# A change to a kernel

A Trainium2 kernel in raw Bass. Each change is traced through the code before it is run; then its result is given, and at the end why.

## The inputs

From the reference program:

~~~python
D_MODEL = 2048
BATCH = 1
SEQ = 256
DEPTH = 1
CHUNK = 64
MIX_WIDTH = D_MODEL
CONV_CH = MIX_WIDTH // 2
SSM_CH = MIX_WIDTH - CONV_CH
CONV_WIDTH = 31
SSM_GROUP_WIDTH = 16
SSM_GROUPS = SSM_CH // SSM_GROUP_WIDTH
SSM_STATE = 64
IN_COLS = 2 * CONV_CH + 2 * SSM_CH
N_GROUPS = 4
EXPERTS_PER_GROUP = 8
TOP_K = 2
D_EXPERT = 512
EPS = 1e-6
kernel_name = 'hymba_conformer_s5_hmoe_trunk'
~~~

The reference program's inputs, by name, type and shape:

~~~text
x: float32 [1, 256, 2048]
c: float32 [1, 2048]
w_ada: float32 [1, 2048, 12288]
b_ada: float32 [1, 12288]
norm1_g: float32 [1, 2048]
w_in: float32 [1, 2048, 4096]
conv_w: float32 [1, 31, 1024]
conv_b: float32 [1, 1024]
conv_ln_g: float32 [1, 1024]
conv_ln_b: float32 [1, 1024]
ssm_a_re: float32 [1, 64, 64]
ssm_a_im: float32 [1, 64, 64]
ssm_b_re: float32 [1, 64, 64, 16]
ssm_b_im: float32 [1, 64, 64, 16]
ssm_c_re: float32 [1, 64, 16, 64]
ssm_c_im: float32 [1, 64, 16, 64]
ssm_d: float32 [1, 1024]
ssm_log_dt: float32 [1, 64]
out_norm_conv_g: float32 [1, 1024]
out_norm_ssm_g: float32 [1, 1024]
w_out: float32 [1, 2048, 2048]
norm2_g: float32 [1, 2048]
router_group_w: float32 [1, 2048, 4]
router_group_b: float32 [1, 4]
router_expert_w: float32 [1, 4, 2048, 8]
router_expert_b: float32 [1, 4, 8]
exp_w_gate: float32 [1, 4, 8, 2048, 512]
exp_w_up: float32 [1, 4, 8, 2048, 512]
exp_w_down: float32 [1, 4, 8, 512, 2048]
final_norm_g: float32 [2048]
~~~

## The kernel

This version passes the check below. Parts that the changes do not touch are left out, as marked.

~~~python
import math
from contextlib import ExitStack
import concourse.bass as bass
from concourse import mybir
ALU = mybir.AluOpType
ACT = mybir.ActivationFunctionType
AX = mybir.AxisListType
F32 = mybir.dt.float32
I32 = mybir.dt.int32
U32 = mybir.dt.uint32
P = 128
D = 2048
T = 256
TT = T // P
KD = D // P
CH = 1024
CT_ = CH // P
TAPS = 31
PAD = TAPS - 1
G, HG, S = 64, 16, 64
PAIRS = G // 2
QUADS = PAIRS // 4
HALF = T // 2
NG, NE, F = 4, 8, 512
EXP = NG * NE
SLOTS = 64
BE = 4
NB = EXP // BE
JOBS = (T // SLOTS) * NB
N = 512
EPS = 1e-6
MAGIC = 1.5 * 2.0 ** 23
TWO_PI_DOWN = 6.283185
PI_DOWN = 3.1415925
# ... lines 35 to 37 left out
RING = 12
UNIT = 2048
A_UNITS, B_UNITS, C_UNITS, D_UNITS = 36, 92, 16, 48
SCALE, CHUNK_0, SHIFT = 0, 16, 20
def ring_use(n):
    if n < A_UNITS:
        if CHUNK_0 <= n < SHIFT:
            return 8 + n - CHUNK_0, 0
        n = n - 4 if n >= SHIFT else n
        return n % 8, n // 8
    r, s = divmod(n - A_UNITS, RING)
    return s, r + (4 if s < 8 else 1)
def turn(n):
    if CHUNK_0 <= n < SHIFT:
        return n + KD
    return n - 4 if SHIFT <= n < A_UNITS else n
D_BASE = A_UNITS + B_UNITS + C_UNITS
JOB_ORDER = [(stage, pr, u, x) for pr in range(2) for stage in range(2) for u in range(4) for x in range(2)] + \
    [(2, pr, u, x) for pr in range(2) for u in range(4) for x in range(2)]
STEPS = [(pr, stage, u) for pr in range(2) for stage in range(2) for u in range(4)]
D_USES = [13 if s < 8 else 10 for s in range(RING)]
CHUNKS = [(2048, "u"), (1024, "gate"), (0, "value"), (1536, "gate"), (512, "value"), (2560, "u"),
          (3072, "out_gate"), (3584, "out_gate")]
FIRST_TILE = [0, 0, 0, 4, 4, 4, 0, 4]
U_CHUNKS, VALUE_CHUNKS = (0, 5), (2, 4)
ADA_PARTS = [2, 3, 4, 5]
DRIVE_AT = [4, 5, 7, 8, 24, 26, 28, 30]
READ_AT = [7, 8, 10, 11, 28, 30, 32, 34]
SUM_AT = [25, 27, 29]
SIDE_STEPS = 35
def side_jobs(g):
    return [("drive", q) for q in range(QUADS) if DRIVE_AT[q] == g] + \
        [("read", q) for q in range(QUADS) if READ_AT[q] == g] + \
        [("sum", n) for n in range(3) if SUM_AT[n] == g]
def tile_stored(q):
    return 2 * U_CHUNKS[q // 4] + (q % 4) // 2 + 1
def trunk(nc, a, out):
    ctx = ExitStack()
    with ctx:
        def sb(name, shape, dt=F32):
            return ctx.enter_context(nc.sbuf_tensor(name, shape, dt))
        def sem(name):
            return ctx.enter_context(nc.semaphore(name))
        ring = sb("ring", [P, RING, UNIT])
        KB = 256
        arena = sb("arena", [P, 122 * KB])
        def at(kb, words, parts=P):
            o = int(kb * KB)
            return arena[0:parts, o:o + words]
# ... lines 87 to 114 left out
        gtmp = at(90, 4 * KB).rearrange("p (b n) -> p b n", b=2)
        xT = at(16, 16 * KB).rearrange("p (k t) -> p k t", k=KD)
        x1p = at(32, 16 * KB).rearrange("p (t k q) -> p t k q", t=TT, k=KD)
        acc = x1
        yexp = [at(kb, 8 * KB).rearrange("p (n c) -> p n c", n=4) for kb in (48, 4)]
# ... lines 120 to 122 left out
        onehot = at(0, 2 * KB).rearrange("p (x s) -> p x s", x=TT * BE)
        pick = at(62, 2 * KB).rearrange("p (t s) -> p t s", t=TT)
        wpick = at(64, 2 * KB).rearrange("p (t s) -> p t s", t=TT)
        junk = at(2, 2 * KB)
# ... lines 127 to 134 left out
        g2 = sb("g2", [P, KD])
        mod = sb("mod", [P, 6, KD])
        bada = sb("bada", [P, 4, KD])
        own = sb("own", [P, 32])
# ... lines 139 to 158 left out
        def small(shape, dt_=F32, parts=P):
            words = math.prod(shape)
            v = arena[0:parts, place[0]:place[0] + words]
            place[0] += words
            if dt_ != F32:
                v = v.bitcast(dt_)
            if len(shape) == 2:
                v = v.rearrange("p (a b) -> p a b", a=shape[0])
            if len(shape) == 3:
                v = v.rearrange("p (a b c) -> p a b c", a=shape[0], b=shape[1])
            return v
        before = small([P])
# ... lines 171 to 202 left out
        ps = ctx.enter_context(nc.psum_tensor("ps", [P, 8, N], F32))
        ab_dram = nc.dram_tensor("scale_shift_scratch", [2, D], F32, kind="Internal").ap()
        gate_dram = nc.dram_tensor("gate_scratch", [2, D], F32, kind="Internal").ap()
# ... lines 206 to 316 left out
        wpicks_ready = sem("weighted_picks_ready")
        gathered = sem("tokens_gathered")
        tok_even = sem("tokens_even_stored")
        tok_odd = sem("tokens_odd_stored")
        picks_turned = sem("picks_turned")
        scatter_ready = sem("scatter_ready")
# ... lines 323 to 343 left out
        def col(v):
            return v.rearrange("(p k) -> p k", k=KD)
        B_LIST, PART_END = [], []
        ada = 0
        for g in range(4, 32):
            if g > 4:
                B_LIST.append((g, "in", g // 4, g % 4))
            for _ in range(3 if g < 20 and g % 2 else 2):
                B_LIST.append((g, "ada", ada // KD, ada % KD))
                ada += 1
# ... lines 354 to 358 left out
        C_ORDER = [(n, q) for n in range(3) for q in (0, 1)] + [(n, q) for n in range(3) for q in (2, 3)] \
            + [(3, q) for q in range(4)]
        OUT_BANKS = [(0, 1), (4, 5), (2, 3), (0, 1)]
# ... lines 362 to 368 left out
            def start(n, s, dst, src):
                if s in last_user:
                    sp.wait_ge(consumed, turn(last_user[s]) + 1)
                last_user[s] = n
                sp.dma_start(dst, src).then_inc(landed[s], 16)
            def w_in_unit(n, chunk, k):
                s, _u = ring_use(n)
                c0 = CHUNKS[chunk][0]
                start(n, s, ring[:, s, :].rearrange("p (k n) -> p k n", k=4), w_in[:, 4 * k:4 * k + 4, c0:c0 + N])
# ... lines 378 to 404 left out
            def job_units(j, e0):
                for m, (stage, pr, u, x) in enumerate(JOB_ORDER):
                    s = m % RING
                    e = e0 + (2 * pr + x)
                    sp.wait_ge(consumed, j * D_UNITS + (D_BASE + m - RING + 1))
                    if stage < 2:
                        w = (w_gate, w_up)[stage]
                        src = w[bass.ds(e, 1), :, u * UNIT:(u + 1) * UNIT].rearrange("e p n -> (e p) n")
                    else:
                        src = w_down[bass.ds(e, 1), u * P:(u + 1) * P, :].rearrange("e p n -> (e p) n")
                    sp.dma_start(ring[:, s, :], src).then_inc(landed[s], 16)
# ... lines 416 to 430 left out
        def _(pe):
            mm = nc.tensor.matmul
            def tr(dst, src, k):
                return nc.tensor.transpose(dst, src, ident[0:k, 0:k])
            def ada_unit(n, bank, k):
                s, u = ring_use(n)
                pe.wait_ge(landed[s], 16 * (u + 1))
                for j in range(4):
                    last = mm(ps[32 * j:32 * j + 32, bank, :], ccol[:, k:k + 1].to_broadcast([P, 32]), ring[:, s, j * N:(j + 1) * N],
                              start=(k == 0), stop=(k == KD - 1), skip_group_check=True)
                return last
            def turn_x(b):
                for k in (2 * b, 2 * b + 1):
                    for t in range(TT):
                        pe.wait_ge(x_normed, t + 1)
                        if b >= 4:
                            pe.wait_ge(x_stored, b - 3)
                        o = (k % 2) * T + t * P
                        last = tr(ps[:, 4 + b % 4, o:o + P], xr[:, t, k:D:KD], P)
                last.then_inc(x_turned, 1)
            def chunk_unit(n, it, u):
                s, use = ring_use(n)
                pe.wait_ge(landed[s], 16 * (use + 1))
                for kk in range(4):
# ... lines 455 to 459 left out
                    for j in range(4):
                        if k == 0 and it > 0 and j % 2 == 0:
                            pe.wait_ge(chunk_stored, 2 * it - 1 + j // 2)
                        last = mm(ps[:, j // 2, (j % 2) * T:(j % 2 + 1) * T],
                                  ring[:, s, kk * N + j * P:kk * N + (j + 1) * P], hT[:, k, :],
                                  start=(k == 0 and j % 2 == 0), stop=(k == KD - 1), skip_group_check=True)
                return last
            pe.wait_ge(c_silu, 1)
# ... lines 468 to 527 left out
            for i in range(4):
                s, _u = ring_use(CHUNK_0 + i)
                for j in range(4):
                    k = 4 * i + j
                    last = mm(ps[32 * j:32 * j + 32, 3, :], mod[:, 0, k:k + 1].to_broadcast([P, 32]),
                              ring[:, s, j * N:(j + 1) * N], start=(i == 0), stop=(i == 3), skip_group_check=True)
                last.then_inc(consumed, 1)
            pe.drain().then_inc(shift_rows, 1)
            pe.wait_ge(shift_rows_kept, 1)
            for j in range(4):
                last = mm(ps[:, 3, j:j + 1], modrow[:, j * P:(j + 1) * P], thirty_second, start=True, stop=True)
            last.then_inc(shift_columns, 1)
            def channel_sum(n):
                pe.wait_ge(sum_consts, 1)
                pe.wait_ge(reduced, n + 1)
                if n < 3:
                    pe.wait_ge(side_stored, sum(g < SUM_AT[n] for g in READ_AT))
                    if n:
                        pe.wait_ge(sum_kept, n)
                else:
                    pe.wait_ge(drive_read, QUADS)
                mm(ps[:, 3 if n < 3 else 7, 0:T], mean_w, csum, start=True, stop=True).then_inc(sums, 1)
            def side(g):
                for job, q in side_jobs(g):
                    if job == "drive":
# ... lines 553 to 556 left out
                        for c in range(2):
                            for r in range(4):
                                rr = slice(32 * r, 32 * r + 32)
                                last = mm(ps[:, 4 + r, c * T:(c + 1) * T], driveT[rr, c, q, :], uT[rr, q, :],
                                          start=True, stop=True)
                        last.then_inc(drive_done, 1)
                    elif job == "read":
# ... lines 564 to 569 left out
                        b = q % 2
                        mm(ps[:, 3, 0:T], skip[:, :], uT[:, q, :], start=True, stop=False, skip_group_check=True)
                        for c, w, x in ((0, 0, 0), (0, 1, 1), (1, 0, 1), (1, 1, 0)):
                            for r in range(4):
                                last = mm(ps[32 * r:32 * r + 32, 3, 0:T], readT[:, c, q, 32 * r:32 * r + 32],
                                          rot[:, b, w, r, x * T:(x + 1) * T], start=False,
                                          stop=(c == 1 and w == 1), skip_group_check=True)
                        last.then_inc(side_done, 1)
                    else:
                        channel_sum(q)
            for g in range(4, 32):
                for m, (step, kind, i, k) in enumerate(B_LIST):
# ... lines 582 to 588 left out
                    else:
                        if k == 0 and i:
                            pe.wait_ge(ada_copied, i)
                        if k == 0 and i == 0:
                            pe.wait_ge(shift_ready, 1)
                        ada_unit(n, 2, k).then_inc(consumed, 1)
# ... lines 595 to 598 left out
            def out_units(ms):
                for m in ms:
# ... lines 601 to 613 left out
                    for kk in range(4):
                        for t in range(TT):
                            if m == 12 and kk == 0:
                                pe.wait_ge(x1_ready, t + 1)
                            first = q == 0 and kk == 0
                            end = q == 3 and kk == 3
                            last = mm(ps[:, OUT_BANKS[c][t], :], src[:, k0 + kk, t * P:(t + 1) * P],
                                      ring[:, s, kk * N:(kk + 1) * N], start=first, stop=end, skip_group_check=True)
                    last.then_inc(consumed, 1)
                    if q == 3:
# ... lines 624 to 637 left out
            def logits(n):
                for k in range(4 * n, 4 * n + 4):
                    if k < 14:
                        pe.wait_ge(x1_kept, k // 2 + 1)
                    else:
                        pe.wait_ge(x1_last_kept, 1)
                    last = mm(ps[0:NG + EXP, 4, 0:T], wr[:, k, :], x1T[:, k, :], start=(k == 0), stop=(k == KD - 1),
                              skip_group_check=True)
                return last
            out_units([0])
            side(33)
            out_units([1])
            side(34)
            out_units([2, 3])
            channel_sum(3)
            out_units([4])
            pe.wait_ge(ab_landed, 16)
            tr(ps[:, 6, 0:2 * KD], ab_rows, 2 * KD).then_inc(ab_turned, 1)
            out_units(range(5, 10))
            turn_x1(0)
            out_units([10, 11])
            turn_x1(1)
            out_units([12, 13])
            turn_x1(2)
            pe.wait_ge(weights_ready, 1)
            pe.wait_ge(token_consts, 1)
            mm(ps[:, 5, 0:NG + EXP], ones, wrbs, start=True, stop=True).then_inc(lbias_done, 1)
            logits(0)
            logits(1)
            out_units([14, 15])
            logits(2)
            turn_x1(3)
            logits(3).then_inc(logits_done, 1)
            pe.wait_ge(logits_biased, 1)
            for t in range(TT):
                last = tr(ps[:, 1, t * 64:t * 64 + NG + EXP], lgT[:, t * P:(t + 1) * P], NG + EXP)
            last.then_inc(logits_turned, 1)
            pe.wait_ge(sel_ready, 1)
            mm(ps[:, 2, 0:EXP], before, sel[:, 0, 2, :], start=True, stop=True)
            mm(ps[:, 2, EXP:2 * EXP], before, sel[:, 1, 2, :], start=True, stop=False)
            mm(ps[:, 2, EXP:2 * EXP], ones, sel[:, 0, 2, :], start=False, stop=True)
            mm(ps[:, 2, 2 * EXP:3 * EXP], ones, sel[:, 0, 2, :], start=True, stop=False)
            mm(ps[:, 2, 2 * EXP:3 * EXP], ones, sel[:, 1, 2, :], start=False, stop=True).then_inc(rank_done, 1)
            def gather(j, i):
                if i == 0:
                    pe.wait_ge(picks_ready, j + 1)
                for k in (2 * i, 2 * i + 1):
                    if k >= 2:
                        pe.wait_ge((tok_even, tok_odd)[k % 2], j * 8 + k // 2)
                    for t in range(TT):
                        last = mm(ps[:, 6 + k % 2, 0:T], x1p[:, t, k, :], pick[:, t, :], start=(t == 0), stop=(t == 1))
                    last.then_inc(gathered, 1)
            def weights(j, m):
                for x in range(2):
                    s = (m + x) % RING
                    pe.wait_ge(landed[s], j * 64 + 16 * (D_USES[s] + (m + x) // RING + 1))
            def gate_up(j, i):
                pr, stage, u = STEPS[i]
                if pr == 0 and stage == 0:
                    pe.wait_ge(tok_even, j * 8 + 2 * u + 2)
                    pe.wait_ge(tok_odd, j * 8 + 2 * u + 2)
                if pr == 1 and u == 0:
                    if stage == 0:
                        pe.wait_ge(gate_silu, j * 2 + 1)
                    else:
                        pe.wait_ge(hidden_ready, j * 2 + 1)
                weights(j, 2 * i)
                for kk in range(4):
                    for x in range(2):
                        s = (2 * i + x) % RING
                        k = 4 * u + kk
                        slot = (2 * pr + x) * SLOTS
                        last = mm(ps[64 * x:64 * x + 64, stage, :], xT[:, k, slot:slot + SLOTS],
                                  ring[:, s, kk * N:(kk + 1) * N], start=(k == 0),
                                  stop=(k == KD - 1), skip_group_check=True)
                        if kk == 3:
                            last.then_inc(consumed, 1)
                if u == 3:
                    pe.drain().then_inc((gate_done, up_done)[stage], 1)
            def turn_hidden(j, pr):
                pe.wait_ge(hidden_ready, j * 2 + pr + 1)
                for i in range(4):
                    last = tr(ps[:, 2 - 2 * pr, i * P:(i + 1) * P], hid[:, i * P:(i + 1) * P], P)
                last.then_inc(hidden_turned, 1)
            def turn_picks(j):
                pe.wait_ge(wpicks_ready, j + 1)
                for p2 in range(2):
                    for t in range(TT):
                        last = tr(ps[:, 6 + p2, t * P:(t + 1) * P], wpick[:, t, p2 * P:(p2 + 1) * P], P)
                last.then_inc(picks_turned, 1)
            def down(j, pr, u):
                if u == 0:
                    pe.wait_ge(hidden_stored, j * 2 + pr + 1)
                m = 32 + 8 * pr + 2 * u
                weights(j, m)
                for n in range(4):
                    if u == 0 and pr == 1:
                        pe.wait_ge(down_stored, j * 8 + n + 1)
                    for x in range(2):
                        half = slice(64 * x, 64 * x + 64)
                        last = mm(ps[half, 2 + n, :], hidT[pr][:, u, half],
                                  ring[:, (m + x) % RING, n * N:(n + 1) * N], start=(u == 0), stop=(u == 3),
                                  skip_group_check=True)
                        if n == 3:
                            last.then_inc(consumed, 1)
                    if u == 3:
                        pe.drain().then_inc(down_done, 1)
            def combine(j, m):
                n, t = divmod(m, 2)
                if m == 0:
                    pe.wait_ge(down_stored, j * 8 + 8)
                    pe.wait_ge(scatter_ready, j + 1)
                    pe.wait_ge(tok_even, j * 8 + 16)
                    pe.wait_ge(tok_odd, j * 8 + 16)
                if m >= 2:
                    pe.wait_ge(added, j * 8 + m - 1)
                for pr in range(2):
                    last = mm(ps[:, 6 + t, :], wpickT[:, pr, t * P:(t + 1) * P], yexp[pr][:, n, :],
                              start=(pr == 0), stop=(pr == 1))
                last.then_inc(combined, 1)
            def combine_last(j, i):
                pr, m = divmod(i, 8)
                n, t = divmod(m, 2) if pr == 0 else (m % 4, m // 4)
                if i == 0:
                    pe.wait_ge(scatter_ready, j + 1)
                if pr == 0 and t == 0 or pr == 1 and t == 0:
                    pe.wait_ge(down_stored, j * 8 + 4 * pr + n + 1)
                if i >= 2:
                    pe.wait_ge(added, j * 8 + i - 1)
                mm(ps[:, 6 + i % 2, :], wpickT[:, pr, t * P:(t + 1) * P], yexp[pr][:, n, :],
                   start=True, stop=True).then_inc(combined, 1)
            def job(j):
                for i in range(8):
                    down(j, i // 4, i % 4)
                    if i == 0:
                        turn_hidden(j, 1)
                        pe.wait_ge(scatter_ready, j + 1)
                    gather(j + 1, i)
                for i in range(16):
                    gate_up(j + 1, i)
                    if i < 8:
                        combine(j, i)
                    if i == 8:
                        turn_hidden(j + 1, 0)
                    if i == 9:
                        pe.wait_ge(added, j * 8 + 8)
                        turn_picks(j + 1)
            pe.wait_ge(x1_permuted, 8)
            gather(0, 0)
            gather(0, 1)
            for i in range(16):
                if i < 3:
                    gather(0, 2 * i + 2)
                    gather(0, 2 * i + 3)
                gate_up(0, i)
                if i == 8:
                    turn_hidden(0, 0)
                if i == 9:
                    turn_picks(0)
            with pe.Fori(0, NB - 1) as j:
                job(j)
            pe.wait_ge(jobs_ready, 1)
            j_last = pe.value_load(job_last[0:1, 0:1], min_val=NB - 1, max_val=JOBS - 1)
            with pe.If(j_last > NB - 1):
                with pe.Fori(NB - 1, j_last) as j:
                    job(j)
            for i in range(8):
                down(j_last, i // 4, i % 4)
                if i == 0:
                    turn_hidden(j_last, 1)
                for m in {4: range(0, 3), 5: range(3, 6), 6: range(6, 8)}.get(i, ()):
                    combine_last(j_last, m)
            for m in range(8, 16):
                combine_last(j_last, m)
        @block.scalar
        def _(act):
            A = nc.scalar.activation
            for dst, src in (
                (ldt[:, :], a["ssm_log_dt"][0].rearrange("(r g) -> r g", g=2)),
                (prm[:, 0, :], a["ssm_a_re"][0].rearrange("(r g) s -> r (g s)", g=2)),
                (prm[:, 1, :], a["ssm_a_im"][0].rearrange("(r g) s -> r (g s)", g=2)),
            ):
                act.dma_start(dst, src).then_inc(setup_landed, 16)
            act.wait_ge(c_landed, 16)
            A(ccol[:, :], ccol[:, :], ACT.Silu).then_inc(c_silu, 1)
            for dst, src in (
                (bst[:, 0, :], a["ssm_b_re"][0].rearrange("(r g) s h -> r (g s h)", g=2)),
                (bst[:, 1, :], a["ssm_b_im"][0].rearrange("(r g) s h -> r (g s h)", g=2)),
                (cwst[0:16, :], a["conv_w"][0, 0:16, :]),
                (cwst[16:TAPS, :], a["conv_w"][0, 16:TAPS, :]),
                (cwst[TAPS:TAPS + 1, :], a["conv_b"]),
                (vst[0:8, :], a["conv_ln_g"][0].rearrange("(c p) -> c p", p=P)),
                (vst[8:16, :], a["conv_ln_b"][0].rearrange("(c p) -> c p", p=P)),
                (vst[16:24, :], a["out_norm_conv_g"][0].rearrange("(c p) -> c p", p=P)),
                (vst[24:32, :], a["out_norm_ssm_g"][0].rearrange("(c p) -> c p", p=P)),
                (vst[32:40, :], a["ssm_d"][0].rearrange("(c p) -> c p", p=P)),
            ):
# ... lines 835 to 871 left out
            act.wait_ge(angle_ready, 2)
            A(prm[:, 8, :], prm[:, 9, :], ACT.Sin, scale=-1.0, bias=halfpi[0:32, :]).then_inc(angle_ready, 1)
            def ada_copy(n):
                act.wait_ge(ada_done, n + 3)
                if n:
                    act.wait_ge(columns_ready, n)
                nc.scalar.copy(modrow[:, :], ps[:, 2, :]).then_inc(ada_copied, 1)
            act.wait_ge(phase_ready, 1)
            for b in range(8):
# ... lines 881 to 883 left out
                nc.scalar.copy(dst, ps[:, 4 + b % 4, :]).then_inc(bc_stored, 1)
            A(sinT, cosT, ACT.Sin, scale=TWO_PI_DOWN).then_inc(table_sin, 1)
            A(rot128[:, 1, :], rot128[:, 0, :], ACT.Sin, scale=TWO_PI_DOWN).then_inc(table_sin, 1)
            act.wait_ge(table_sin, 2)
            A(cosT, cosT, ACT.Abs).then_inc(table_abs, 1)
            A(rot128[:, 0, :], rot128[:, 0, :], ACT.Abs).then_inc(table_abs, 1)
            act.wait_ge(table_abs, 2)
            A(cosT, cosT, ACT.Sin, scale=-TWO_PI_DOWN, bias=halfpi[:, :]).then_inc(tables_ready, 1)
            A(rot128[:, 0, :], rot128[:, 0, :], ACT.Sin, scale=-TWO_PI_DOWN, bias=halfpi[:, :]).then_inc(tables_ready, 1)
            act.wait_ge(wr_staged, 1)
            nc.scalar.copy(wr, wr_early).then_inc(wr_ready, 1)
# ... lines 895 to 900 left out
            KIND = {"u": (ACT.Copy, uT), "gate": (ACT.Sigmoid, zT[:, :, PAD:]), "value": (ACT.Copy, vals),
                    "out_gate": (ACT.Sigmoid, sgT)}
            for g in range(SIDE_STEPS):
                it, u = divmod(g, 4)
                if u == 3 and it < 8:
                    act.wait_ge(chunk_done, it + 1)
                    func, dst = KIND[CHUNKS[it][1]]
# ... lines 908 to 911 left out
                    if it == 0:
                        act.wait_ge(shift_kept, 1)
                        for c in range(4):
                            ins = A(uT[:, c, :], ps[:, c // 2, (c % 2) * T:(c % 2 + 1) * T], ACT.Identity,
                                    bias=chunk_shift[:, c:c + 1])
                            if c % 2:
# ... lines 918 to 938 left out
                if g == SUM_AT[1] + 1:
                    act.wait_ge(scaled, 1)
                    for c in range(CT_):
                        A(conv[:, c, :], conv[:, c, :], ACT.Silu, scale=vT[:, 0, c:c + 1],
                          bias=vT[:, 1, c:c + 1]).then_inc(swished, 1)
                    act.wait_ge(swished, CT_)
                    A(sq, conv, ACT.Square).then_inc(squares, 1)
                if g == 14:
                    act.wait_ge(parts_ready, 1)
                    act.dma_start(col(gate_dram[0]), mod[:, 2, :]).then_inc(gate_stored, 16)
                if g == 26:
                    act.wait_ge(parts_ready, 3)
                    for i, part in enumerate((4, 3)):
                        act.dma_start(col(ab_dram[i]), mod[:, part, :]).then_inc(ab_stored, 16)
                if g == 30:
                    act.wait_ge(ab_stored, 32)
# ... lines 955 to 963 left out
            act.wait_ge(parts_ready, 4)
            act.dma_start(col(gate_dram[1]), mod[:, 5, :]).then_inc(gate_stored, 16)
            def turned(n, h):
                act.wait_ge(x1_turned, 2 * n + h + 1)
                nc.scalar.copy(x1T[:, 4 * n + 2 * h:4 * n + 2 * h + 2, :].rearrange("p k t -> p (k t)"),
                               ps[:, 6 + h, :]).then_inc(x1_kept, 1)
            def square_x1(c):
                for t in range(TT):
                    n = 2 * c + t
                    act.wait_ge(x1_ready, n + 1)
                    if n:
                        act.wait_ge(x1_squares, n)
                    A(x1sq, x1[:, t, c * N:(c + 1) * N], ACT.Square,
                      accum_out=ss[:, t * 4 + c:t * 4 + c + 1]).then_inc(x1_squares, 1)
            def permute_x1(c):
                if c == 0:
                    act.wait_ge(sums, 4)
                for t in range(TT):
                    nc.scalar.copy(x1p[:, t, :, 32 * c:32 * c + 32],
                                   x1[:, t, c * N:(c + 1) * N].rearrange("p (q k) -> p k q", k=KD)).then_inc(x1_permuted, 1)
            square_x1(0)
            permute_x1(0)
            square_x1(1)
            permute_x1(1)
            for c in range(3):
                for h in range(2):
                    turned(c, h)
                if c == 0:
                    square_x1(2)
                    permute_x1(2)
            square_x1(3)
            turned(3, 0)
            act.wait_ge(n2_var, 1)
            A(rstd[:, 2:4], rstd[:, 0:2], ACT.Sqrt).then_inc(n2_root, 1)
            permute_x1(3)
            act.wait_ge(logits_done, 1)
            nc.scalar.copy(lgT[:, :], ps[0:NG + EXP, 4, 0:T]).then_inc(logits_biased, 1)
            act.wait_ge(exp_in, 1)
            A(rt[:, :, 0:4], rt[:, :, 0:4], ACT.Exp).then_inc(exp_done, 1)
            act.wait_ge(exp_in, 2)
            A(rt[:, :, 6:7], rt[:, :, 5:6], ACT.Exp).then_inc(exp_done, 1)
            act.wait_ge(gate_stored, 32)
            act.dma_start(gate2, gate_dram[1:2, :].to_broadcast([P, D])).then_inc(gate2_landed, 16)
            act.dma_start(fgain, a["final_norm_g"].rearrange("(o d) -> o d", o=1).to_broadcast([P, D])).then_inc(gain_landed, 16)
            def odd_tokens(j, k):
                act.wait_ge(gathered, j * KD + k + 1)
                A(xT[:, k, :], ps[:, 7, 0:T], ACT.Identity, scale=mod[:, 4, k:k + 1],
                  bias=mod[:, 3, k:k + 1]).then_inc(tok_odd, 1)
            def gate_silus(j, pr):
                act.wait_ge(gate_done, j * 2 + pr + 1)
                A(silu, ps[:, 0, :], ACT.Silu).then_inc(gate_silu, 1)
            def store_hidden(j, pr):
                act.wait_ge(hidden_turned, j * 2 + pr + 1)
                nc.scalar.copy(hidT[pr].rearrange("p j s -> p (j s)"), ps[:, 2 - 2 * pr, :]).then_inc(hidden_stored, 1)
            def job(j):
                store_hidden(j, 1)
                for k in range(1, KD, 2):
                    odd_tokens(j + 1, k)
                gate_silus(j + 1, 0)
                store_hidden(j + 1, 0)
                gate_silus(j + 1, 1)
            for k in range(1, KD, 2):
                odd_tokens(0, k)
            gate_silus(0, 0)
            store_hidden(0, 0)
            gate_silus(0, 1)
            with act.Fori(0, NB - 1) as j:
                job(j)
            act.wait_ge(jobs_ready, 1)
            j_last = act.value_load(job_last[0:1, 0:1], min_val=NB - 1, max_val=JOBS - 1)
            with act.If(j_last > NB - 1):
                with act.Fori(NB - 1, j_last) as j:
                    job(j)
            store_hidden(j_last, 1)
            def final_root(t):
                act.wait_ge(fin_var, t + 1)
                A(rstd[:, 2 + t:3 + t], rstd[:, t:t + 1], ACT.Sqrt).then_inc(fin_root, 1)
            for i in range(8):
                t, n = divmod(i, 4)
                act.wait_ge(added, j_last * 8 + 8 + i + 1)
                if i:
                    act.wait_ge(fin_sq, i)
                A(junk, acc[:, t, n * N:(n + 1) * N], ACT.Square, accum_out=ss[:, t * 4 + n:t * 4 + n + 1]).then_inc(fin_sq, 1)
                if i == 5:
                    final_root(0)
            final_root(1)
        @block.gpsimd
        def _(pool):
            gp_ = nc.gpsimd
            n = [0]
            def link(ins):
                n[0] += 1
                ins.then_inc(pool_order, 1)
                pool.wait_ge(pool_order, n[0])
            link(gp_.memset(ident[:, :], 0.0))
            link(gp_.affine_select(out=ident[:, :], in_=ident[:, :], compare_op=ALU.not_equal, fill=1.0, base=0,
                                   pattern=[[-1, P]], channel_multiplier=1))
            link(gp_.iota(iota_i, pattern=[[1, P]], base=0, channel_multiplier=0))
            link(gp_.iota(part_i, pattern=[[0, 1]], base=0, channel_multiplier=1))
            link(gp_.memset(halfpi[:, :], math.pi / 2))
            link(gp_.memset(thirty_second, 1.0 / 32))
            gp_.memset(eps[:, :], EPS).then_inc(consts_ready, 1)
            gp_.memset(at(114, 8 * KB), 0.0).then_inc(blocks_zero, 1)
            def diagonal(q):
                if q:
                    pool.wait_ge(side_done, q)
                gp_.tensor_scalar(skip[:, :], ident[:, :], vT[:, 4, q:q + 1], None, ALU.mult).then_inc(skip_ready, 1)
            def columns(n):
# ... lines 1072 to 1075 left out
                while w > 1:
                    link(gp_.tensor_tensor(row[:, 0:w, :], row[:, 0:w, :], row[:, w:2 * w, :], ALU.add))
                    w //= 2
                part = mod[:, ADA_PARTS[n], :]
                gp_.tensor_tensor(part, row[:, 0, :], row[:, 1, :], ALU.add).then_inc(columns_ready, 1)
                pool.wait_ge(columns_ready, n + 1)
# ... lines 1082 to 1090 left out
            def z_tiles(h):
                pool.wait_ge(chunk_stored, 2 * VALUE_CHUNKS[h] + 2)
                z = zT[:, 4 * h:4 * h + 4, PAD:]
                return gp_.tensor_tensor(z, z, vals, ALU.mult).then_inc(z_ready, 1)
# ... lines 1095 to 1130 left out
            def row_sums(dst):
                w = JOBS // 2
                while w:
                    link(gp_.tensor_tensor(jm[:, :, 0:w], jm[:, :, 0:w], jm[:, :, w:2 * w], ALU.add))
                    w //= 2
                link(gp_.tensor_copy(dst, jm[:, :, 0]))
# ... lines 1137 to 1151 left out
        def _(dve):
            V = nc.vector
            n = [0]
            def link(ins):
                n[0] += 1
                ins.then_inc(vec_order, 1)
                dve.wait_ge(vec_order, n[0])
# ... lines 1159 to 1177 left out
            def by_group(v):
                return v.rearrange("p (g s) -> p g s", g=2)
# ... lines 1180 to 1211 left out
            def columns(bank, part):
                dve.wait_ge(ada_done, 1 + bank // 2)
                link(V.tensor_tensor(modrow[:, :].rearrange("p (i k) -> p i k", k=KD),
                                     ps[:, bank, :].rearrange("p (i k) -> p i k", k=KD),
                                     own[:, :].unsqueeze(2).to_broadcast([P, 32, KD]), ALU.mult))
                link(V.tensor_reduce(mod[:, part, :], modrow[:, :].rearrange("p (i k) -> p k i", k=KD), AX.X, ALU.add))
            dve.wait_ge(late_landed, 16 * 4)
            columns(0, 1)
            link(V.tensor_tensor(mod[:, 1, :], mod[:, 1, :], bada1[:, 1, :], ALU.add))
            link(V.scalar_tensor_tensor(mod[:, 1, :], mod[:, 1, :], 1.0, g1[:, :], ALU.add, ALU.mult))
            dve.wait_ge(x_stored, 8)
            for k in range(KD):
                V.tensor_scalar(hT[:, k, :], hT[:, k, :], mod[:, 1, k:k + 1], None, ALU.mult).then_inc(scaled_x, 1)
            dve.wait_ge(scaled_x, KD)
            dve.wait_ge(setup_landed, 16 * 15)
            for c in range(2):
                for g in range(2):
                    ins = V.tensor_scalar(cexp[:, c, :, g, :], cst[:, c, :, :], odd[:, g:g + 1], None, ALU.mult)
                    if c == 0 or g == 0:
                        link(ins)
                    else:
# ... lines 1233 to 1242 left out
            for c, (p1, p2, op) in enumerate(((b_re, b_im, ALU.subtract), (b_im, b_re, ALU.add))):
                link(V.tensor_tensor(m1, p1, fr, ALU.mult))
                link(V.tensor_tensor(m2, p2, fi, ALU.mult))
                for g in range(2):
                    half = slice(64 * g, 64 * g + 64)
                    ins = V.tensor_tensor(bdiag[half, c, :, g, :], m1[half], m2[half], op)
                    if c == 1 and g == 1:
                        ins.then_inc(bdiag_ready, 1)
                    else:
# ... lines 1252 to 1259 left out
            columns(2, 0)
            V.tensor_tensor(mod[:, 0, :], mod[:, 0, :], bada1[:, 0, :], ALU.add).then_inc(shift_ready, 1)
            dve.wait_ge(shift_ready, 1)
            dve.wait_ge(shift_rows, 1)
            V.tensor_copy(modrow[:, :], ps[:, 3, :]).then_inc(shift_rows_kept, 1)
            dve.wait_ge(chunk_done, 1)
            for k in range(KD):
                V.tensor_scalar(hT[:, k, :], hT[:, k, :], mod[:, 0, k:k + 1], None, ALU.add).then_inc(h_ready, 1)
                if k == 3:
                    dve.wait_ge(shift_columns, 1)
# ... lines 1270 to 1329 left out
            def over_tiles(v):
                return v.unsqueeze(1).to_broadcast([P, CT_, T])
            def add_tiles(v):
                V.tensor_reduce(csum, v.rearrange("p c t -> p t c"), AX.X, ALU.add).then_inc(reduced, 1)
            def centre():
                dve.wait_ge(sum_kept, 1)
                V.tensor_tensor(conv, conv, over_tiles(stat[:, 0, :]), ALU.subtract).then_inc(centred, 1)
            def add_squares(n):
                dve.wait_ge(squares, n)
                dve.wait_ge(sums, n)
                add_tiles(sq)
            def scale_conv():
                dve.wait_ge(sum_kept, 2)
                dve.wait_ge(centred, 1)
                link(V.reciprocal(stat[:, 1, :], stat[:, 1, :]))
                V.tensor_tensor(conv, conv, over_tiles(stat[:, 1, :]), ALU.mult).then_inc(scaled, 1)
            def norm_conv():
                dve.wait_ge(sum_kept, 3)
                link(V.reciprocal(stat[:, 0, :], stat[:, 0, :]))
                for c in range(CT_):
                    V.scalar_tensor_tensor(conv[:, c, :], conv[:, c, :], vT[:, 2, c:c + 1], stat[:, 0, :], ALU.mult,
                                           ALU.mult).then_inc(yc_ready, 1)
# ... lines 1352 to 1381 left out
            for m in range(8):
                c, t = divmod(m, 2)
                if m == 4:
                    dve.wait_ge(wr_ready, 1)
                    scale, shift = (ab[:, i * KD:(i + 1) * KD].unsqueeze(2).to_broadcast([P, KD, NG + EXP]) for i in range(2))
                    link(V.tensor_tensor(wrb, wr, shift, ALU.mult))
                    link(V.tensor_reduce(wrbs, wrb.rearrange("p k e -> p e k"), AX.X, ALU.add))
                    V.tensor_tensor(wr, wr, scale, ALU.mult).then_inc(weights_ready, 1)
                dve.wait_ge(out_done, c + 1)
                link(V.tensor_tensor(gtmp[:, t, :], ps[:, OUT_BANKS[c][t], :], gate1[:, c * N:(c + 1) * N], ALU.mult))
# ... lines 1392 to 1432 left out
                                        ALU.mult, ALU.add))
            io = iota[:, 0:EXP].unsqueeze(1).to_broadcast([P, TT, EXP])
            for i in range(2):
                link(V.tensor_tensor(sel[:, :, i, :], io, rt[:, :, 8 + i:9 + i].to_broadcast([P, TT, EXP]), ALU.is_equal))
            V.tensor_tensor(sel[:, :, 2, :], sel[:, :, 0, :], sel[:, :, 1, :], ALU.add).then_inc(sel_ready, 1)
            dve.wait_ge(exp_done, 2)
            link(V.tensor_reduce(rt[:, :, 10:11], rt[:, :, 0:4], AX.X, ALU.add))
            link(V.tensor_scalar(rt[:, :, 11:12], rt[:, :, 6:7], 1.0, None, ALU.add))
            link(V.tensor_tensor(rt[:, :, 10:11], rt[:, :, 10:11], rt[:, :, 11:12], ALU.mult))
            link(V.reciprocal(rt[:, :, 12:13], rt[:, :, 10:11]))
            link(V.tensor_tensor(rt[:, :, 13:14], rt[:, :, 12:13], rt[:, :, 6:7], ALU.mult))
            dve.wait_ge(sel_ready, 1)
            for i in range(2):
                link(V.tensor_tensor(sel[:, :, i, :], sel[:, :, i, :], rt[:, :, 12 + i:13 + i].to_broadcast([P, TT, EXP]),
                                     ALU.mult))
            link(V.tensor_tensor(comb[:, :, :], sel[:, :, 0, :], sel[:, :, 1, :], ALU.add))
            dve.wait_ge(rank_done, 1)
            link(V.scalar_tensor_tensor(rank[:, :, :], ps[:, 2, 0:2 * EXP].rearrange("p (t e) -> p t e", t=TT), 1.0,
                                        sel[:, :, 2, :], ALU.add, ALU.mult))
            link(V.tensor_scalar(rank[:, :, :], rank[:, :, :], 1.0, None, ALU.subtract))
            V.tensor_copy(counts, ps[:, 2, 2 * EXP:3 * EXP]).then_inc(counts_ready, 1)
            dve.wait_ge(counts_ready, 1)
            PICK_STEPS = 3
            ranks = rankc.rearrange("p t e -> p (t e)")
            each = [P, TT * BE, SLOTS]
            def picks(j, e0, first_rank):
                if first_rank is None:
                    V.tensor_copy(rankc[:, :, :], rank[:, :, bass.ds(e0, BE)]).then_inc(pick_order, 1)
                else:
                    V.tensor_scalar(rankc[:, :, :], rank[:, :, bass.ds(e0, BE)], first_rank, None,
                                    ALU.subtract).then_inc(pick_order, 1)
                dve.wait_ge(pick_order, j * PICK_STEPS + 1)
                V.tensor_tensor(onehot, iota[:, 0:SLOTS].unsqueeze(1).to_broadcast(each),
                                ranks.unsqueeze(2).to_broadcast(each), ALU.is_equal).then_inc(pick_order, 1)
                dve.wait_ge(pick_order, j * PICK_STEPS + 2)
                V.tensor_tensor(pick, onehot.rearrange("p (t e) s -> p t (e s)", t=TT),
                                rstd[:, 0:2].unsqueeze(2).to_broadcast([P, TT, BE * SLOTS]), ALU.mult).then_inc(picks_ready, 1)
                V.tensor_copy(rankc[:, :, :], comb[:, :, bass.ds(e0, BE)]).then_inc(pick_order, 1)
                dve.wait_ge(pick_order, j * PICK_STEPS + 3)
                V.tensor_tensor(wpick.rearrange("p t (e s) -> p (t e) s", e=BE), onehot,
                                ranks.unsqueeze(2).to_broadcast(each), ALU.mult).then_inc(wpicks_ready, 1)
                dve.wait_ge(wpicks_ready, j + 1)
            def even_tokens(j, i):
                k = 2 * i
                dve.wait_ge(gathered, j * KD + k + 1)
                V.tensor_scalar(xT[:, k, :], ps[:, 6, 0:T], mod[:, 4, k:k + 1],
                                mod[:, 3, k:k + 1], ALU.mult, ALU.add).then_inc(tok_even, 1)
            def store_down(j, pr):
                for n in range(4):
                    dve.wait_ge(down_done, j * 8 + 4 * pr + n + 1)
                    V.tensor_tensor(yexp[pr][:, n, :], ps[:, 2 + n, :], gate2[:, n * N:(n + 1) * N],
                                    ALU.mult).then_inc(down_stored, 1)
            def hidden(j, pr):
                dve.wait_ge(up_done, j * 2 + pr + 1)
                dve.wait_ge(gate_silu, j * 2 + pr + 1)
                V.tensor_tensor(hid, silu, ps[:, 1, :], ALU.mult).then_inc(hidden_ready, 1)
            def store_picks(j):
                dve.wait_ge(picks_turned, j + 1)
                V.tensor_copy(wpickT[:, 0, :], ps[:, 6, 0:T]).then_inc(scatter_half, 1)
                V.tensor_copy(wpickT[:, 1, :], ps[:, 7, 0:T]).then_inc(scatter_ready, 1)
            def add(j, i, n, t, bank):
                cc = slice(n * N, (n + 1) * N)
                dve.wait_ge(combined, j * 8 + i + 1)
                V.tensor_tensor(acc[:, t, cc], acc[:, t, cc], ps[:, bank, :], ALU.add).then_inc(added, 1)
            def job(j, next_picks):
                for i in range(8):
                    if i % 4 == 3:
                        store_down(j, i // 4)
                    even_tokens(j + 1, i)
                for m in range(8):
                    add(j, m, m // 2, m % 2, 6 + m % 2)
                dve.wait_ge(added, j * 8 + 8)
                hidden(j + 1, 0)
                store_picks(j + 1)
                next_picks()
                hidden(j + 1, 1)
            def listed_picks(j):
                e0 = dve.value_load(jobi[0:1, bass.ds(j, 1)], min_val=0, max_val=EXP - BE)
                dve.wait_ge(tok_odd, j * 8)
                picks(j, e0, jobtab[:, 1, bass.ds(j, 1)])
            def counted_picks(j):
                dve.wait_ge(tok_odd, j * 8)
                picks(j, j * BE, None)
            picks(0, 0, None)
            dve.wait_ge(gate2_landed, 16)
            for i in range(8):
                even_tokens(0, i)
            hidden(0, 0)
            store_picks(0)
            counted_picks(1)
            hidden(0, 1)
            with dve.Fori(0, NB - 2) as j:
                job(j, lambda: counted_picks(j + 2))
            def first_listed():
                dve.wait_ge(jobs_ready, 1)
                e0 = dve.value_load(jobi[0:1, NB:NB + 1], min_val=0, max_val=EXP - BE)
                dve.wait_ge(tok_odd, NB * 8)
                picks(NB, e0, jobtab[:, 1, NB:NB + 1])
            job(NB - 2, first_listed)
            j_last = dve.value_load(job_last[0:1, 0:1], min_val=NB - 1, max_val=JOBS - 1)
            with dve.If(j_last > NB - 1):
                with dve.Fori(NB - 1, j_last) as j:
                    job(j, lambda: listed_picks(j + 2))
            def final_var(t):
                dve.wait_ge(fin_sq, 4 * t + 4)
                link(V.tensor_reduce(rstd[:, t:t + 1], ss[:, 4 * t:4 * t + 4], AX.X, ALU.add))
                V.tensor_scalar(rstd[:, t:t + 1], rstd[:, t:t + 1], 1.0 / D, EPS, ALU.mult, ALU.add).then_inc(fin_var, 1)
            def final_rows(t):
                dve.wait_ge(fin_root, t + 1)
                link(V.reciprocal(rstd[:, t:t + 1], rstd[:, 2 + t:3 + t]))
                for h in range(2):
                    cc = slice(h * D // 2, (h + 1) * D // 2)
                    V.scalar_tensor_tensor(acc[:, t, cc], acc[:, t, cc], rstd[:, t:t + 1], fgain[:, cc], ALU.mult,
                                           ALU.mult).then_inc(fin_out, 1)
# ... lines 1547 to 1560 left out
NAMES = ["x", "c", "w_ada", "b_ada", "norm1_g", "w_in", "conv_w", "conv_b", "conv_ln_g", "conv_ln_b", "ssm_a_re",
# ... lines 1562 to 1564 left out
def kernel(**inputs):
# ... lines 1566 to 1570 left out
    for name in NAMES:
        arr = np.ascontiguousarray(inputs[name])
        arrays[f"in_{name}"] = arr
        aps[name] = nc.dram_tensor(f"in_{name}", arr.shape, mybir.dt.from_np(arr.dtype), kind="ExternalInput").ap()
    out = nc.dram_tensor("out_x", [1, T, D], F32, kind="ExternalOutput").ap()
# ... lines 1576 to 1579 left out
~~~

## The check

Each version is built for the chip and then run in the instruction-level simulator with its race detector on. The run must end, and the outputs must be finite and agree with the reference within bounds. A version can fail by a data race, a semaphore race, a deadlock, NaN or inf, wrong values, a read of memory that it has not written, or a refusal by the build. The simulator fills memory that was never written with NaN and refuses most reads of bytes that still belong to an earlier tile.

## Change 1, to the kernel above

~~~diff
--- before.py
+++ after.py
@@ -681,11 +681,12 @@
             def gather(j, i):
                 if i == 0:
                     pe.wait_ge(picks_ready, j + 1)
-                for k in (2 * i, 2 * i + 1):
-                    if k >= 2:
-                        pe.wait_ge((tok_even, tok_odd)[k % 2], j * 8 + k // 2)
+                for k in range(4 * i, 4 * i + 4):
+                    if k >= 4 and k % 2 == 0:
+                        pe.wait_ge((tok_even, tok_odd)[k // 2 % 2], j * 8 + 2 * i)
                     for t in range(TT):
-                        last = mm(ps[:, 6 + k % 2, 0:T], x1p[:, t, k, :], pick[:, t, :], start=(t == 0), stop=(t == 1))
+                        last = mm(ps[:, 6 + k // 2 % 2, k % 2 * T:k % 2 * T + T], x1p[:, t, k, :], pick[:, t, :],
+                                  start=(t == 0 and k % 2 == 0), stop=(t == 1), skip_group_check=True)
                     last.then_inc(gathered, 1)
             def weights(j, m):
                 for x in range(2):
@@ -772,10 +773,12 @@
                     if i == 0:
                         turn_hidden(j, 1)
                         pe.wait_ge(scatter_ready, j + 1)
-                    gather(j + 1, i)
+                    if i % 2:
+                        gather(j + 1, i // 2)
                 for i in range(16):
                     gate_up(j + 1, i)
-                    if i < 8:
+                    if i < 8 and i % 2:
+                        combine(j, i - 1)
                         combine(j, i)
                     if i == 8:
                         turn_hidden(j + 1, 0)
@@ -784,11 +787,9 @@
                         turn_picks(j + 1)
             pe.wait_ge(x1_permuted, 8)
             gather(0, 0)
-            gather(0, 1)
             for i in range(16):
                 if i < 3:
-                    gather(0, 2 * i + 2)
-                    gather(0, 2 * i + 3)
+                    gather(0, i + 1)
                 gate_up(0, i)
                 if i == 8:
                     turn_hidden(0, 0)
@@ -1006,8 +1007,8 @@
             act.dma_start(gate2, gate_dram[1:2, :].to_broadcast([P, D])).then_inc(gate2_landed, 16)
             act.dma_start(fgain, a["final_norm_g"].rearrange("(o d) -> o d", o=1).to_broadcast([P, D])).then_inc(gain_landed, 16)
             def odd_tokens(j, k):
-                act.wait_ge(gathered, j * KD + k + 1)
-                A(xT[:, k, :], ps[:, 7, 0:T], ACT.Identity, scale=mod[:, 4, k:k + 1],
+                act.wait_ge(gathered, j * KD + (k | 1) + 1)
+                A(xT[:, k, :], ps[:, 7, k % 2 * T:k % 2 * T + T], ACT.Identity, scale=mod[:, 4, k:k + 1],
                   bias=mod[:, 3, k:k + 1]).then_inc(tok_odd, 1)
             def gate_silus(j, pr):
                 act.wait_ge(gate_done, j * 2 + pr + 1)
@@ -1017,12 +1018,12 @@
                 nc.scalar.copy(hidT[pr].rearrange("p j s -> p (j s)"), ps[:, 2 - 2 * pr, :]).then_inc(hidden_stored, 1)
             def job(j):
                 store_hidden(j, 1)
-                for k in range(1, KD, 2):
+                for k in [k for k in range(KD) if k % 4 >= 2]:
                     odd_tokens(j + 1, k)
                 gate_silus(j + 1, 0)
                 store_hidden(j + 1, 0)
                 gate_silus(j + 1, 1)
-            for k in range(1, KD, 2):
+            for k in [k for k in range(KD) if k % 4 >= 2]:
                 odd_tokens(0, k)
             gate_silus(0, 0)
             store_hidden(0, 0)
@@ -1473,9 +1474,9 @@
                                 ranks.unsqueeze(2).to_broadcast(each), ALU.mult).then_inc(wpicks_ready, 1)
                 dve.wait_ge(wpicks_ready, j + 1)
             def even_tokens(j, i):
-                k = 2 * i
-                dve.wait_ge(gathered, j * KD + k + 1)
-                V.tensor_scalar(xT[:, k, :], ps[:, 6, 0:T], mod[:, 4, k:k + 1],
+                k = i // 2 * 4 + i % 2
+                dve.wait_ge(gathered, j * KD + (k | 1) + 1)
+                V.tensor_scalar(xT[:, k, :], ps[:, 6, k % 2 * T:k % 2 * T + T], mod[:, 4, k:k + 1],
                                 mod[:, 3, k:k + 1], ALU.mult, ALU.add).then_inc(tok_even, 1)
             def store_down(j, pr):
                 for n in range(4):
@@ -1496,7 +1497,7 @@
                 V.tensor_tensor(acc[:, t, cc], acc[:, t, cc], ps[:, bank, :], ALU.add).then_inc(added, 1)
             def job(j, next_picks):
                 for i in range(8):
-                    if i % 4 == 3:
+                    if i == 2 or i == 6:
                         store_down(j, i // 4)
                     even_tokens(j + 1, i)
                 for m in range(8):
~~~

### Trace

1. Hunks in order.
- `gather`: four k per call instead of two; k goes to bank `6 + k // 2 % 2`, columns `k % 2 * T`; `start` only for even k at t = 0; waits on `tok_even`/`tok_odd` at `j * 8 + 2 * i`, for even k ≥ 4.
- PE `job`: `gather(j + 1, i // 2)` after the downs with odd i; `combine` issued in pairs after `gate_up` with odd i < 8.
- PE prologue: `gather(0, 0)`, then `gather(0, i + 1)` for i < 3.
- `odd_tokens`: waits `gathered` at `(k | 1) + 1`, reads a half of bank 7; ScalarE takes k = 2, 3, 6, 7, 10, 11, 14, 15.
- `even_tokens`: k = 0, 1, 4, 5, 8, 9, 12, 13 from halves of bank 6.
- VectorE `job`: `store_down` before i = 2 and i = 6 instead of 3 and 7.

2. Shapes. `ps` is `[P, 8, 512]` fp32 and T = 256, so columns 0:256 and 256:512 fit one bank. Writer and reader agree: k = 0, 1 go to bank 6 (VectorE), k = 2, 3 to bank 7 (ScalarE), k = 13 to bank `6 + 6 % 2` = 6, columns 256:512, which `even_tokens` with i = 7 reads (k = 3·4 + 1 = 13). All 16 k are covered once. `gathered` still gains 16 per job, `tok_even` and `tok_odd` 8 each.

3. Do two groups in one bank spoil each other? The Trainium skill, "PSUM — Partial Sum Buffer", states that the first-matmul flag clears the written-bits of the whole bank on the quadrants written, and that a matmul without it overwrites where the bit is clear and adds where it is set. k = 0, t = 0 has `start=True`, all 128 partitions: bank 6 cleared, columns 0:256 written. t = 1 adds. k = 1, t = 0 has `start=False` and finds columns 256:512 clear, so it overwrites; t = 1 adds. The columns are disjoint and only the first matmul carries the flag, so both sums are right.

4. Can a reader meet TensorE in its bank? For k = 0 and k = 1 the wait is `gathered >= j*16 + 2`, which the last matmul of k = 1 posts. The same page states that matmuls complete in program order, so both halves are complete. The next write to bank 6 is k = 4 (i = 1): `k // 2 % 2` = 0, wait `tok_even >= j*8 + 2`, the reads of k = 0, 1. k = 6 waits `tok_odd >= j*8 + 2` (k = 2, 3). Last trip, i = 3: k = 12 waits `tok_even >= j*8 + 6` (through k = 9), k = 14 waits `tok_odd >= j*8 + 6` (through k = 11). Each overwrite follows both reads.

5. Are the unchanged waits in `gate_up` still enough? For u they ask `j*8 + 2u + 2` on both semaphores and read `xT` k = 4u..4u+3. u = 0: even count 2 is k = 0, 1; odd count 2 is k = 2, 3. u = 3: count 8 on both covers k = 12..15. Exact.

6. Prologue. `gather(0, 0)` waits `picks_ready >= 1`, gives `gathered` = 4. `gather(0, 1)` needs counts of 2, which need only `gathered` 2 and 4. `gate_up(0, 0)` needs the same counts. `gather(0, 3)` precedes `gate_up(0, 2)`. Every `gathered` count that these need is met by earlier PE work.

7. First gather of a job, k = 0..3 unwaited on `tok_*`. Banks 6 and 7 last held `turn_picks(j)`, read by `store_picks`, whose second copy posts `scatter_ready` after the first copy on the in-order VectorE queue. `pe.wait_ge(scatter_ready, j + 1)` stands at i = 0, and `gather(j + 1, 0)` now comes at i = 1, later. The picks transposes fill only columns 0:256; the upper halves were last read by `add`, ordered by `pe.wait_ge(added, j * 8 + 8)` before `turn_picks`. In job 0 the upper halves were last read by prologue tokens, which `gate_up(0, 3)` waited out at count 8.

8. Deadlock in the down phase? PE order: d0, turn_hidden, d1, G0, d2, d3, G1, d4, d5, G2, d6, d7, G3. VectorE order: e0, e1, `store_down(j, 0)`, e2..e5, `store_down(j, 1)`, e6, e7.
- e0, e1 need `gathered` +2 from G0. `store_down(j, 0)` needs `down_done` +1..4 from d3, which waits only on weights.
- G1 needs `tok_even` +2 (e0, e1) and `tok_odd` +2; ScalarE runs `store_hidden(j, 1)` after `turn_hidden`, then k = 2, 3 at `gathered` +4.
- d4 needs `hidden_stored` and `down_stored` +1..4: given by the store just run.
- e2, e3 (k = 4, 5) need +6 from G1. G2 needs `tok_even` +4. e4, e5 need +10 from G2.
- `store_down(j, 1)` needs d7. G3 follows d7 and needs `tok_even` +6 (e5), posted before the store. e6, e7 need +14 from G3.
No wait points forward in its own chain.

9. Does the earlier `store_down(j, 1)` overwrite `yexp[1]` too soon? It waits on `down_done` from d7 of job j, a drain after the combines of job j − 1. `yexp[1]` is KB 4..12, clear of `onehot` (0..2) and `junk` (2..4). The producer wait is the same as before.

10. Paired `combine`. After `gate_up(j+1, 1)`: `combine(j, 0)` waits `down_stored` +8, `scatter_ready`, and `tok_even`/`tok_odd >= j*8 + 16`, so all token reads of both banks, both halves, are done; `combine(j, 1)` follows directly into bank 7. m = 2 waits `added >= j*8 + 1` (the add from bank 6), m = 3 waits +2 (bank 7), m = 7 waits +6 (add 5, bank 7). The adds need only `combined`, and VectorE reaches them after e7. All eight m are issued in order, so `combined` and `added` counts hold. `gate_up(j+1, 4)` needs `gate_silu` from ScalarE, independent of the adds; `hidden` follows the eight adds, and `turn_hidden` at i = 8 comes after `combine(j, 7)`.

11. `pick` and `xT` reuse. `picks(j + 2)` rewrites `pick` after `tok_odd >= (j+2)*8`; the eighth odd read of job j + 1 waited `gathered` +16, so every gather has finished reading. `xT[:, k]` for job j + 1 is written after `gathered` from G0, issued after all `gate_up(j, ·)` matmuls. The `consumed` sequence is untouched, since neither `gather` nor `combine` posts it. The SP side and the VectorE tail (lines 1547 to 1560) are left out; the last job's `combine_last` is unchanged.

12. Weighing. No step found an unordered access, a cycle or a wrong index. The riskiest new access is the `start=False` matmul for odd k into the upper half of banks 6 and 7 with readers of the lower half; the bank-wide clear at even k makes it overwrite, and the `(k | 1) + 1` wait on `gathered` keeps readers out until it completes. The version should pass.

Verdict before the run: it passes the check (chance of passing: 90 in 100).

### Result

The version passed the check. It also gave the right result on a Trainium2 chip.

## Why change 1 passed

A near version failed with a data race:

~~~text
PsumBankConflict: PSUM bank conflict (core 0): DVE READ(ps) and the earlier PE WRITE(ps) both use PSUM bank 6, partitions 0-31, and nothing orders them: the earlier instruction is PE instruction #1454 and engine DVE is only synchronized with PE instructions through #1452.
Prior Instruction I-2897 :  PE Matmult out=[dt.float32@ps_set+3328:[[4096, 128], [1, 256]]] in=[dt.float32@arena_set+16128:[[31232, 128], [1, 256]], dt.float32@arena_set+10368:[[31232, 128], [1, 128]]] start_tensor_calc=False stop_tensor_calc=True tile_size=(128, 128) tile_position=(0, 0)  update:S[tokens_gathered]++1
[cut]
~~~

From that version to this one (the hunks that bear on the fault; one other is left out):

~~~diff
--- before.py
+++ after.py
@@ -683,6 +683,6 @@
                     pe.wait_ge(picks_ready, j + 1)
                 for k in range(4 * i, 4 * i + 4):
-                    if k >= 4:
-                        pe.wait_ge((tok_even, tok_odd)[k % 2], j * 8 + k // 2 - 1)
+                    if k >= 4 and k % 2 == 0:
+                        pe.wait_ge((tok_even, tok_odd)[k // 2 % 2], j * 8 + 2 * i)
                     for t in range(TT):
                         last = mm(ps[:, 6 + k // 2 % 2, k % 2 * T:k % 2 * T + T], x1p[:, t, k, :], pick[:, t, :],
@@ -1008,6 +1008,6 @@
             act.dma_start(fgain, a["final_norm_g"].rearrange("(o d) -> o d", o=1).to_broadcast([P, D])).then_inc(gain_landed, 16)
             def odd_tokens(j, k):
-                act.wait_ge(gathered, j * KD + k + 1)
-                A(xT[:, k, :], ps[:, 6 + k // 2 % 2, T:2 * T], ACT.Identity, scale=mod[:, 4, k:k + 1],
+                act.wait_ge(gathered, j * KD + (k | 1) + 1)
+                A(xT[:, k, :], ps[:, 7, k % 2 * T:k % 2 * T + T], ACT.Identity, scale=mod[:, 4, k:k + 1],
                   bias=mod[:, 3, k:k + 1]).then_inc(tok_odd, 1)
             def gate_silus(j, pr):
@@ -1019,10 +1019,10 @@
             def job(j):
                 store_hidden(j, 1)
-                for k in range(1, KD, 2):
+                for k in [k for k in range(KD) if k % 4 >= 2]:
                     odd_tokens(j + 1, k)
                 gate_silus(j + 1, 0)
                 store_hidden(j + 1, 0)
                 gate_silus(j + 1, 1)
-            for k in range(1, KD, 2):
+            for k in [k for k in range(KD) if k % 4 >= 2]:
                 odd_tokens(0, k)
             gate_silus(0, 0)
@@ -1475,7 +1475,7 @@
                 dve.wait_ge(wpicks_ready, j + 1)
             def even_tokens(j, i):
-                k = 2 * i
-                dve.wait_ge(gathered, j * KD + k + 1)
-                V.tensor_scalar(xT[:, k, :], ps[:, 6 + k // 2 % 2, 0:T], mod[:, 4, k:k + 1],
+                k = i // 2 * 4 + i % 2
+                dve.wait_ge(gathered, j * KD + (k | 1) + 1)
+                V.tensor_scalar(xT[:, k, :], ps[:, 6, k % 2 * T:k % 2 * T + T], mod[:, 4, k:k + 1],
                                 mod[:, 3, k:k + 1], ALU.mult, ALU.add).then_inc(tok_even, 1)
             def store_down(j, pr):
~~~

The change packs two k into one PSUM bank, so TensorE writes the upper half of bank 6 or 7 after the lower half is complete. The Trainium skill, "PSUM — Partial Sum Buffer", states the deciding rule: two engines on one bank × quadrant collide even at disjoint columns, so the guard goes by bank. The closing lines are the waits on `gathered` at `j * KD + (k | 1) + 1` in `even_tokens` and `odd_tokens`: a reader enters only after both halves are written. `j * 8 + 2 * i` in `gather` then holds the next write until both reads are done.

The near version waited at `j * KD + k + 1`. For k = 0 that is count 1, posted by PE instruction #1452, while k = 1's matmuls still wrote bank 6. The message names that write: #1454, offset 3328 = 6·512 + 256, `start_tensor_calc=False`, updating `tokens_gathered`. Its operand offset 10368 = 32·256 + 2048 + 128 is `x1p[:, 1, 1, :]`, so the write is k = 1, t = 1. The message is cut before the reader's line, but VectorE is synchronized through #1452, two matmuls earlier (k = 0, t = 1), and `even_tokens` holds the only printed VectorE wait on `gathered`, so the reader is `even_tokens` with k = 0. That version also split each bank between VectorE and ScalarE, a second collision under the same rule (not run apart); the passing version gives each engine its own bank. Before the change the `k + 1` wait sufficed, since each bank held one k.

The trace in hindsight. The forecast was right. Step 4 decided it, with the `(k | 1) + 1` wait and the reuse counts +2 and +6; step 3 closed the shared accumulation bits. Step 10 misplaces one wait: "`gate_up(j+1, 4)` needs `gate_silu`" is false; `STEPS[4]` is (0, 1, 0), and the `gate_silu` wait needs pr = 1, u = 0, stage 0, which is i = 8. No cycle follows, so the finding stands. Step 11 leaned on left-out lines (the VectorE tail, the SP loads); the pass, and the right result on the chip, settle those for this input.

To carry over. When two matmul outputs are packed into halves of one PSUM bank on the same quadrants, check that each reader waits for the last write to the whole bank or that the later write waits for that reader, that one engine reads each bank × quadrant at a time, and that no `start` clears the bank's written-bits while the other group is still accumulating.
